# A change to a kernel

A Trainium2 kernel in Tile for eight cores. Each change is traced through the code before it is run; then its result is given, and at the end why.

## The inputs

From the reference program:

~~~python
D_MODEL = 1024
BATCH = 1
SEQ = 512
DEPTH = 2
CHUNK = 64
Q_BLOCK = 128
N_A_LAYERS = DEPTH // 2
N_B_LAYERS = DEPTH - N_A_LAYERS
CONV_WIDTH = 31
D_FF = 4 * D_MODEL
N_HEADS = 8
QK_NOPE_DIM = 128
QK_ROPE_DIM = 64
QK_HEAD_DIM = QK_NOPE_DIM + QK_ROPE_DIM
V_HEAD_DIM = 128
Q_LORA_RANK = 384
KV_LORA_RANK = 256
ROPE_BASE = 10000.0
RMS_EPS = 1e-6
LN_EPS = 1e-5
kernel_name = "yoco_conformer_conv_mla_hybrid"
_drawn_inputs = setup_float32
def setup_float32(seed: int = 0) -> dict:
    key = jax.random.key(0)
    ks = jax.random.split(key, 40)
    f32 = jnp.float32
    def nrm(k, shape, fan_in):
        return jax.random.normal(k, shape, f32) * (fan_in ** -0.5)
    def gain(k, shape):
        return 1.0 + 0.1 * jax.random.normal(k, shape, f32)
    def bias(k, shape):
        return 0.02 * jax.random.normal(k, shape, f32)
    D = D_MODEL
    return {
        "x": jax.random.normal(ks[0], (BATCH, SEQ, D), f32),
        "mix_pre_g": gain(ks[1], (DEPTH, D)),
        "mix_post_g": gain(ks[2], (DEPTH, D)),
        "ffn_pre_g": gain(ks[3], (DEPTH, D)),
        "ffn_post_g": gain(ks[4], (DEPTH, D)),
        "w_ff1": nrm(ks[5], (DEPTH, D, D_FF), D),
        "w_ff2": nrm(ks[6], (DEPTH, D_FF, D), D_FF),
        "conv_w_pw1": nrm(ks[7], (N_A_LAYERS, D, 2 * D), D),
        "conv_b_pw1": bias(ks[8], (N_A_LAYERS, 2 * D)),
        "conv_w_dw": nrm(ks[9], (N_A_LAYERS, CONV_WIDTH, D), CONV_WIDTH),
        "conv_b_dw": bias(ks[10], (N_A_LAYERS, D)),
        "conv_ln_g": gain(ks[11], (N_A_LAYERS, D)),
        "conv_ln_b": bias(ks[12], (N_A_LAYERS, D)),
        "conv_w_pw2": nrm(ks[13], (N_A_LAYERS, D, D), D),
        "conv_b_pw2": bias(ks[14], (N_A_LAYERS, D)),
        "mla_w_dq": nrm(ks[15], (N_B_LAYERS, D, Q_LORA_RANK), D),
        "mla_q_norm_g": gain(ks[16], (N_B_LAYERS, Q_LORA_RANK)),
        "mla_w_uq": nrm(ks[17], (N_B_LAYERS, Q_LORA_RANK, N_HEADS * QK_HEAD_DIM), Q_LORA_RANK),
        "mla_w_o": nrm(ks[18], (N_B_LAYERS, N_HEADS * V_HEAD_DIM, D), N_HEADS * V_HEAD_DIM),
        "kv_in_g": gain(ks[19], (D,)),
        "kv_w_dkv": nrm(ks[20], (D, KV_LORA_RANK), D),
        "kv_norm_g": gain(ks[21], (KV_LORA_RANK,)),
        "kv_w_kr": nrm(ks[22], (D, QK_ROPE_DIM), D),
        "kv_w_uk": nrm(ks[23], (KV_LORA_RANK, N_HEADS * QK_NOPE_DIM), KV_LORA_RANK),
        "kv_w_uv": nrm(ks[24], (KV_LORA_RANK, N_HEADS * V_HEAD_DIM), KV_LORA_RANK),
    }
def setup_float32(seed=0):
    import zlib
    import numpy as np
    out = dict(_drawn_inputs(seed))
    spreads = {}
    factors = {'conv_b_pw1': 2.948, 'conv_ln_b': 2.856, 'mla_q_norm_g': 3.893}
    for name, (base, spread) in spreads.items():
        noise = np.random.default_rng([zlib.crc32(name.encode()), seed]).standard_normal(out[name].shape)
        drawn = base * np.exp(spread * noise) if base else spread * noise
        out[name] = __import__('jax').numpy.asarray(drawn.astype(out[name].dtype))
    for name, factor in factors.items():
        out[name] = (out[name] * factor).astype(out[name].dtype)
    return out
def setup_inputs():
    return {k: jnp.asarray(v).astype(jnp.bfloat16) for k, v in setup_float32(0).items()}
~~~

## The kernel

This version passes the check below. Parts that the changes do not touch are left out, as marked.

~~~python
import numpy as np
import ml_dtypes
from concourse import mybir, bass
from concourse.libnrt import PhysicalAddress, get_dma_mask_from_physical, logical_to_physical_core_id
BF = mybir.dt.bfloat16
F32 = mybir.dt.float32
AF = mybir.ActivationFunctionType
OP = mybir.AluOpType
GRP = [list(range(8))]
ALL8 = ("core_a", "core_b", "hbm")
NARM = 128
RMS_EPS = 1e-6
LN_EPS = 1e-5
def input_shard_spec():
    return {
        "w_ff1": (None, None, "hbm"),
        "w_ff2": (None, "hbm", None),
        "conv_w_dw": (None, None, ALL8),
        "conv_b_dw": (None, ALL8),
        "mla_w_uq": (None, None, "hbm"),
        "mla_w_o": (None, "hbm", None),
        "kv_w_uk": (None, "hbm"),
        "kv_w_uv": (None, "hbm"),
    }
# ... lines 25 to 31 left out
        pa = PhysicalAddress.from_phys(ph, node_id=node)
        out.append((r, ph, pa.rid, pa.pnc, get_dma_mask_from_physical(arm.pa.phys, ph)))
    return rank, out
def eight(m):
    bits = [e for e in range(16) if m >> e & 1]
    return sum(1 << e for e in bits[-8:])
C_C, C_S, C_SEL, C_CT, C_ST, C_MR, C_QI = 0, 64, 128, 192, 320, 448, 960
C_PM = 1088
C_W = 1090
def core_tables():
# ... lines 42 to 44 left out
    C = np.concatenate([cos, cos], 1)
    S = np.concatenate([-sin, sin], 1)
# ... lines 47 to 65 left out
def kernel(tc, ins, outs):
    nc = tc.nc
    V, A, G, T = nc.vector, nc.scalar, nc.gpsimd, nc.tensor
# ... lines 69 to 71 left out
    with tc.manual_schedule(), tc.sbuf_pool(name="sb", bufs=1) as pool, tc.sbuf_pool(name="wts", bufs=4) as wp, \
            tc.psum_pool(name="ps", bufs=8) as pp:
        def bank():
            return pp.tile([128, 512], F32, name="bk", tag="bk")
        def tbank():
            return pp.tile([128, 8, 128], BF, name="bk", tag="bk")
        def t8():
            return pool.tile([128, 4096], BF, name="t8", tag="t8", bufs=2)[:]
        def small(name, w=1):
            return pool.tile([128, w], F32, name=name)
        ex_u = pool.tile([128, 8, 128], BF, name="ex_u")
        ex_f = [[pool.tile([128, 512], BF, name=f"ex_f{l}{h}") for h in range(2)] for l in range(2)]
        ex_o = [pool.tile([128, 512], BF, name=f"ex_o{h}") for h in range(2)]
        ex_l = pool.tile([128, 3, 8, 64], BF, name="ex_l")
        ex_h = [pool.tile([128, 3, 512], BF, name=f"ex_h{h}") for h in range(2)]
        scr_w = pool.tile([128, 512], BF, name="scr_w")
        V.memset(scr_w[:], 1.0)
        for h in range(2):
            V.memset(ex_h[h][:], 0.0)
        def warm(n, w=512, b=None):
            wb = bank() if b is None else b
            for _ in range(n):
                T.matmul(wb[:, 0:w], scr_w[:, 0:128], scr_w[:, 0:w], start=True, stop=True)
# ... lines 95 to 97 left out
        def after(i, f):
            tc.add_manual_dep(i.ins, f.ins.name,
                              mybir.DependencyInfo(mybir.DependencyClass.Sync, mybir.DependencyReason.DATA), reason="order")
        def hold(f):
            held.append(f)
        def load(dst, src, depth=4):
            i = nc.sync.dma_start(out=dst, in_=src)
            while held:
                after(i, held.pop())
            if len(chain) >= depth:
                tc.add_manual_dep(i.ins, chain[-depth].name,
                                  mybir.DependencyInfo(mybir.DependencyClass.Sync, mybir.DependencyReason.DATA),
                                  reason="queue depth")
            chain.append(i.ins)
        def tiny(dst, src):
            nc.sync.dma_start(out=dst, in_=src)
        ident = pool.tile([128, 128], BF, name="ident")
        xt = t8().rearrange("p (t d) -> p t d", t=4)
        RA_MP = 0
        R_MP, R_FP, R_KV, R_LG, R_LB, R_QN, R_KN = 0, 8, 24, 32, 40, 48, 51
        vecsA = pool.tile([8, 128], BF, name="vecsA")
        vecs1 = pool.tile([3, 128], BF, name="vecs1")
        vecsT = pool.tile([31, 128], BF, name="vecsT")
        vecsB = pool.tile([53, 128], BF, name="vecsB")
        nc.sync.dma_start(out=xt[:, 0, :], in_=x[0, 0:128, :])
        A.dma_start(out=vecsA[:], in_=ins["mix_pre_g"][0].rearrange("(k c) -> k c", c=128))
        A.dma_start(out=ident[:], in_=ident_d[:, :])
        A.dma_start(out=vecsT[:], in_=ins["conv_w_dw"][0])
# ... lines 126 to 129 left out
        G.dma_start(out=vecs1[0:2, :],
                    in_=ins["conv_b_pw1"][0].rearrange("(s c) -> s c", s=2)[:, bass.ds(gpid * 128, 128)])
        wpw1 = pool.tile([128, 2048], BF, name="t4", tag="t4", bufs=1)[:].rearrange("p (k c) -> p k c", k=8)
# ... lines 133 to 135 left out
        tab = pool.tile([128, C_W], BF, name="tab")
        x_own = pool.tile([128, 1024], BF, name="x_own")
        bpw2 = pool.tile([1, 1024], BF, name="bpw2")
        wpw2 = [wp.tile([128, 4, 1024], BF, name="w2", tag="w2") for _ in range(2)]
# ... lines 140 to 146 left out
        gbr = pool.tile([128, 1024], BF, name="gbr")
# ... lines 148 to 152 left out
        tiny(bpw2[:], ins["conv_b_pw2"][:, :])
        gb = {}
        def load_gb(name, src):
            gb[name] = pool.tile([128, 1024], BF, name="gb", tag="gb", bufs=2)
            load(gb[name][:], src.partition_broadcast(128))
        load_gb("mpost0", ins["mix_post_g"][0])
        w1c, w2c = [[], []], [[], []]
        def load_w1(l, c):
            w = wp.tile([128, 8, 512], BF, name="w1", tag="w1")
            src = ins["w_ff1"][l, :, c * 512:(c + 1) * 512].rearrange("(k p) c -> p k c", p=128)
            for k in range(0, 8, 2):
                load(w[:, k:k + 2, :], src[:, k:k + 2, :])
            w1c[l].append(w)
        def load_w2(l, c, k0=0, k1=4):
            if k0 == 0:
                w2c[l].append(wp.tile([128, 4, 1024], BF, name="w2", tag="w2"))
            src = ins["w_ff2"][l, c * 512:(c + 1) * 512, :].rearrange("(k p) c -> p k c", p=128)
            for k in range(k0, k1):
                load(w2c[l][c][:, k, :], src[:, k, :])
        load_w1(0, 0)
        with tc.collective(replica_groups=GRP, shared_outs=shared, sems=10) as cc:
            def pair_send(sends):
                for arm in tc.SwitchCoreId([mybir.EngineType.Pool], n=NARM):
                    rank, ps = peers(arm)
                    r, ph, rid, pnc, m = ps[rank ^ 1]
                    for dst, src, sem in sends:
                        cc.remote_dma(dst[:], src[:], remote_sem=sem, pid=pnc, routing_id=rid, dma_engine_mask=m)
                for dst, src, sem in sends:
                    cc.wait_inc(sem, 16, acquire=[dst[:]])
            mh = small("mh")
            V.memset(mh[:], -0.5)
            ones = pool.tile([128, 128], BF, name="ones")
            V.memset(ones[:], 1.0)
            onesD = pool.tile([128, 128], BF, name="onesD")
            V.memset(onesD[:], 1.0 / 1024)
            up = pool.tile([128, 544], BF, name="up")
            V.memset(up[:, 0:32], 0.0)
            scr = pool.tile([128, 1024], BF, name="scr")
            scr2 = pool.tile([128, 1024], BF, name="scr2")
            def rsq(dst, src, scale, eps, w=1):
                tmp = pool.tile([128, w], F32, name="rsqt", tag="rsqt", bufs=4)
                V.tensor_scalar(tmp[:], src, scale, eps, OP.mult, OP.add)
                G.tensor_tensor(dst, tmp[:], mh[:], OP.pow)
            ident32 = pool.tile([128, 32], BF, name="ident32")
# ... lines 197 to 204 left out
            tapb = pool.tile([128, 31], BF, name="tapb")
            diag = pool.tile([128, 31, 32], BF, name="diag")
# ... lines 207 to 210 left out
            us = pool.tile([128, 8, 128], BF, name="us")
            crs = [pool.tile([128, 512], BF, name=f"crs{r}") for r in range(4)]
            xb = {}
            def xtrans(t):
                bs = xb[t] = [tbank()] if t < 3 else [tbank(), tbank()]
                for k in (range(8) if t < 3 else (4, 5, 6, 7, 0, 1, 2, 3)):
                    T.transpose(bs[k // 4 % len(bs)][:, k, :], xt[:, t, k * 128:(k + 1) * 128], ident[:])
            def gain_evac(t, k0, k1, b):
                V.tensor_tensor(xT[:, k0:k1, t * 128:(t + 1) * 128], b[:, k0:k1, :],
                                vA[:, RA_MP + k0:RA_MP + k1].unsqueeze(2).broadcast_to([128, k1 - k0, 128]), OP.mult)
            def xsq(t):
                A.activation(scr[:], xt[:, t, :], AF.Square, accum_out=ssq[:, t:t + 1])
            def xrs(t):
                rsq(rs[:, t:t + 1], ssq[:, t:t + 1], 1.0 / 1024, RMS_EPS)
            rdg = pool.tile([128, 4, 128], BF, name="rdg")
            def rdiag(t):
                V.tensor_scalar(rdg[:, t, :], ident[:], rs[:, t:t + 1], None, OP.mult)
            Rb = pool.tile([128, 512], F32, name="Rb")
            def rrow(hf):
                b = bank()
                for t in (2 * hf, 2 * hf + 1):
                    T.matmul(b[:, (t % 2) * 128:(t % 2 + 1) * 128], ones[:], rdg[:, t, :], start=True, stop=True)
                A.activation(Rb[:, hf * 256:hf * 256 + 256], b[:, 0:256], AF.Copy)
            pb1 = {}
            def pw1(hf, s):
                b = pb1[hf, s] = bank()
                for k in range(8):
                    T.matmul(b[:, 0:256], wpw1[:, k, s * 128:(s + 1) * 128], xT[:, k, hf * 256:hf * 256 + 256],
                             start=(k == 0), stop=(k == 7))
            ths = {}
            def glu_gate(hf):
                th = ths[hf] = pool.tile([128, 256], F32, name="th", tag="th", bufs=2)
                V.tensor_tensor(th[:], pb1[hf, 1][:, 0:256], Rb[:, hf * 256:hf * 256 + 256], OP.mult)
            def glu_sig(hf):
                A.activation(ths[hf][:], ths[hf][:], AF.Tanh, bias=bgH[:], scale=0.5)
                V.tensor_scalar(ths[hf][:], ths[hf][:], 0.5, 0.5, OP.mult, OP.add)
            def glu_out(hf):
                at = pool.tile([128, 256], F32, name="at", tag="at", bufs=2)
                V.tensor_tensor(at[:], pb1[hf, 0][:, 0:256], Rb[:, hf * 256:hf * 256 + 256], OP.mult)
                V.scalar_tensor_tensor(up[:, 30 + hf * 256:286 + hf * 256], at[:], v1[:, 0:1], ths[hf][:],
                                       OP.add, OP.mult)
# ... lines 252 to 263 left out
            def conv_evac():
                for r in range(4):
                    if r % 2 == 0:
                        V.tensor_copy(crs[r][:], cr[r][:])
                    else:
                        A.activation(crs[r][:], cr[r][:], AF.Copy)
            def conv_out():
                fins = [bank(), bank()]
                for r in range(4):
                    for hf in range(2):
                        T.matmul(fins[hf][32 * r:32 * r + 32, 0:256], ident32[:], crs[r][:, hf * 256:hf * 256 + 256],
                                 start=True, stop=True, skip_group_check=True, tile_position=(0, 32 * r))
                for hf in range(2):
                    o_ = us[:, 4 * hf:4 * hf + 4, :].rearrange("p (j d) t -> p j d t", d=2)
                    i_ = fins[hf][:, 0:256].rearrange("p (j t) -> p j t", j=2).unsqueeze(2).broadcast_to([128, 2, 2, 128])
                    if hf == 0:
                        hold(V.tensor_scalar(o_, i_, v1[:, 2:3], None, OP.add))
                    else:
                        A.activation(o_, i_, AF.Identity, bias=v1[:, 2:3])
# ... lines 283 to 338 left out
            dgg = pool.tile([128, 8, 128], BF, name="dgg")
            for k in range(8):
                V.tensor_scalar(dgg[:, k, :], ident[:], vH[:, k:k + 1], None, OP.mult)
            conv_evac()
            warm(4)
            conv_out()
            cc.remote_dma_broadcast_einops(ex_u[:], us[:], remote_sem=cc.sems[0], rearrange="R p S f -> S p R f")
            for c in range(1, 4):
                load_w1(0, c)
            for c in range(2):
                load_w2(0, c)
            mr2 = pool.tile([128, 2], BF, name="mr2")
            mrow = pool.tile([128, 128], BF, name="mrow")
            V.memset(mrow[:], 0.0)
            m = [bank(), bank()]
            for h in range(2):
# ... lines 355 to 359 left out
            sq = pool.tile([128, 8, 128], BF, name="sq")
# ... lines 361 to 365 left out
            for k in range(8):
                T.matmul(e2_p[:, 0:1], sq[:, k, :], onesD[:, 0:1], start=(k == 0), stop=(k == 7))
            lst = small("lst", 6)
            V.tensor_copy(lst[:, 0:1], mean_p[:, 0:1])
            V.tensor_scalar(lst[:, 1:2], lst[:, 0:1], lst[:, 0:1], -1.0, OP.mult, OP.mult)
            V.tensor_scalar(lst[:, 1:2], lst[:, 1:2], LN_EPS, None, OP.add)
            V.tensor_scalar(lst[:, 2:3], e2_p[:, 0:1], lst[:, 1:2], LN_EPS, OP.add, OP.max)
            G.tensor_tensor(lst[:, 3:4], lst[:, 2:3], mh[:], OP.pow)
            dgl = pool.tile([128, 128], BF, name="dg", tag="dg", bufs=2)
            V.tensor_scalar(dgl[:], ident[:], lst[:, 3:4], None, OP.mult)
            V.tensor_tensor(mr2[:, 1:2], lst[:, 3:4], lst[:, 0:1], OP.mult)
            rl_p, mr_p = bank(), bank()
            warm(4)
            T.matmul(rl_p[:, 0:128], ones[:], dgl[:], start=True, stop=True)
            T.matmul(mr_p[0:2, 0:128], mr2[:], ident[:], start=True, stop=True)
            rln = pool.tile([128, 128], BF, name="rln")
            V.tensor_copy(rln[:], rl_p[:, 0:128])
            A.activation(mrow[0:2, :], mr_p[0:2, 0:128], AF.Copy)
            warm(2)
            yn = pool.tile([128, 8, 128], BF, name="yn")
            sl = pool.tile([128, 8, 128], BF, name="sl")
            tn = pool.tile([128, 8, 128], BF, name="tn")
# ... lines 388 to 391 left out
            for g2 in range(2):
                ks_ = slice(g2 * 4, g2 * 4 + 4)
                for k in range(g2 * 4, g2 * 4 + 4):
                    o_ = zps[g2][:, (k % 4) * 128:(k % 4 + 1) * 128]
                    T.matmul(o_, dgg[:, k, :], yn[:, k, :], start=True, stop=False)
                    T.matmul(o_, gbr[:, k * 128:(k + 1) * 128], mrow[:], start=False, stop=True)
                A.activation(tn[:, ks_].rearrange("p k c -> p (k c)"), zps[g2][:], AF.Tanh)
                V.scalar_tensor_tensor(sl[:, ks_].rearrange("p k c -> p (k c)"), tn[:, ks_].rearrange("p k c -> p (k c)"), 1.0,
                                       zps[g2][:], OP.add, OP.mult)
            warm(1)
            for h in range(2):
                for k in range(8):
                    T.matmul(m[h][:], sl[:, k, :], wpw2[k // 4][:, k % 4, h * 512:(h + 1) * 512], start=False, stop=(k == 7))
            wdq = pool.tile([128, 8, 384], BF, name="wdq")
            wuq = pool.tile([128, 3, 768], BF, name="wuq")
            wuv = pool.tile([128, 2, 512], BF, name="wuv")
# ... lines 408 to 426 left out
            uqr = pool.tile([128, 3, 4, 64], BF, name="uqr")
            uqs = pool.tile([128, 3, 4, 64], BF, name="uqs")
            ukT = pool.tile([128, 4, 256], BF, name="ukT")
            class Post:
                def __init__(self, name, m, h_in, g, e2):
                    self.name, self.m, self.h_in, self.g, self.e2 = name, m, h_in, g, e2
                    self.st = small(name + "s", 8)
                    self.mg = pool.tile([128, 1024], BF, name="mg", tag="mg", bufs=2)
                    self.hT = None
                    self.n = 0
                def pieces(self, ids):
                    for i in ids:
                        b, c0, w = self.m[i]
                        A.activation(scr[:, c0:c0 + w], b, AF.Square, accum_out=self.st[:, i:i + 1])
                    for i in ids:
                        b, c0, w = self.m[i]
                        self.acc(i)
                        V.tensor_tensor(self.mg[:, c0:c0 + w], b, gb[self.g][:, c0:c0 + w], OP.mult)
                def acc(self, i):
                    st = self.st
                    V.tensor_scalar(st[:, 4 + self.n:5 + self.n], st[:, i:i + 1], 1.0 / 1024,
                                    self.e2 if self.n == 0 else st[:, 3 + self.n:4 + self.n], OP.mult, OP.add)
                    self.n += 1
                    if self.n == len(self.m):
                        G.tensor_tensor(st[:, 3:4], st[:, 3 + self.n:4 + self.n], mh[:], OP.pow)
                def base(self):
                    self.hT = [bank(), bank()]
                    for k in range(8):
                        T.matmul(self.hT[k // 4][:, (k % 4) * 128:(k % 4 + 1) * 128], self.h_in[:, k * 128:(k + 1) * 128], ident[:],
                                 start=(k % 4 == 0), stop=False, skip_group_check=True)
                def trans(self):
                    dg = pool.tile([128, 128], BF, name="dg", tag="dg", bufs=2)
                    V.tensor_scalar(dg[:], ident[:], self.st[:, 3:4], None, OP.mult)
                    for k in (4, 5, 6, 7, 0, 1, 2, 3):
                        T.matmul(self.hT[k // 4][:, (k % 4) * 128:(k % 4 + 1) * 128], self.mg[:, k * 128:(k + 1) * 128], dg[:],
                                 start=False, stop=True, skip_group_check=True)
                def evac(self, name, row, engs):
                    hT = pool.tile([128, 8, 128], BF, name="hT", tag="hT", bufs=2)
                    for i in range(2):
                        if row is None:
                            o_ = hT[:, i * 4:i * 4 + 4, :].rearrange("p k c -> p (k c)")
                            if engs[i] == "V":
                                V.tensor_copy(o_, self.hT[i][:])
                            else:
                                A.activation(o_, self.hT[i][:], AF.Copy)
                        elif engs[i] == "V":
                            V.tensor_tensor(hT[:, i * 4:i * 4 + 4, :], self.hT[i][:].rearrange("p (k c) -> p k c", k=4),
                                            vT[:, row + i * 4:row + i * 4 + 4].unsqueeze(2).broadcast_to([128, 4, 128]), OP.mult)
                        else:
                            for k in range(i * 4, i * 4 + 4):
                                A.activation(hT[:, k, :], self.hT[i][:, (k % 4) * 128:(k % 4 + 1) * 128], AF.Copy,
                                             scale=vT[:, row + k:row + k + 1])
                    return hT
                def new_h(self):
                    hn = pool.tile([128, 1024], BF, name="hn", tag="hn", bufs=3)
                    for h in range(2):
                        ss = slice(h * 512, h * 512 + 512)
                        V.scalar_tensor_tensor(hn[:, ss], self.mg[:, ss], self.st[:, 3:4], self.h_in[:, ss], OP.mult, OP.add)
                    self.h = hn
                    return hn
                def stat(self, name):
                    st = small(name, 3)
                    for h in range(2):
                        A.activation(scr[:, h * 512:h * 512 + 512], self.h[:, h * 512:h * 512 + 512], AF.Square,
                                     accum_out=st[:, (0, 2)[h]:(1, 3)[h]])
                    V.tensor_scalar(st[:, 1:2], st[:, 0:1], 1.0 / 1024, RMS_EPS, OP.mult, OP.add)
                    V.tensor_scalar(st[:, 1:2], st[:, 2:3], 1.0 / 1024, st[:, 1:2], OP.mult, OP.add)
                    return st
            def evac_out(ps, engs="VA"):
                sb = pool.tile([128, 512], BF, name="sb", tag="sb", bufs=3)
                w = 512 // len(ps)
                for i, b in enumerate(ps):
                    if engs[i] == "V":
                        f = V.tensor_copy(sb[:, i * w:i * w + w], b)
                    else:
                        f = A.activation(sb[:, i * w:i * w + w], b, AF.Copy)
                return sb, f
            def pair_add(ps, ex):
                w = 512 // len(ps)
                for i, b in enumerate(ps):
                    T.matmul(b, ident[:], ex[:, i * w:i * w + w], start=False, stop=True, skip_group_check=True)
            def out_banks():
                bs = [bank(), bank(), bank()]
                pa = [bs[0][:]]
                pb = [bs[1][:, 0:256], bs[2][:, 0:256]]
                return pa, pb, [(bs[0][:], 0, 512), (bs[1][:, 0:256], 512, 256), (bs[2][:, 0:256], 768, 256)]
            def ffn(l, P0, hT, sems):
                h = P0.new_h()
                st = P0.stat(f"fst{l}")
                e2 = small(f"e2{l}")
                V.tensor_scalar(e2[:], st[:, 1:2], st[:, 1:2], RMS_EPS, OP.mult, OP.mult)
                r = pool.tile([128, 16, 128], BF, name="r", tag="r")
                for c in range(4):
                    b = bank()
                    for jj in range(4):
                        for k in (4, 5, 6, 7, 0, 1, 2, 3):
                            T.matmul(b[:, jj * 128:(jj + 1) * 128], w1c[l][c][:, k, jj * 128:(jj + 1) * 128], hT[:, k, :],
                                     start=(k == 4), stop=(k == 3))
                    rr = pool.tile([128, 512], F32, name="rr", tag="rr", bufs=2)
                    A.activation(rr[:], b[:], AF.Relu)
                    V.tensor_tensor(r[:, c * 4:c * 4 + 4, :].rearrange("p k c -> p (k c)"), rr[:], rr[:], OP.mult)
                pa, pb, pieces = out_banks()
                P1 = Post(f"pf{l}", pieces, h, f"fpost{l}", e2[:])
                for j in range(16):
                    T.matmul(pa[0], r[:, j, :], w2c[l][j // 4][:, j % 4, 0:512], start=(j == 0), stop=(j == 15))
                sa, _ = evac_out(pa)
                if l == 0:
                    for k in range(8):
                        V.tensor_scalar(wkv[:, k, :], wkv[:, k, :], vT[:, R_KV + k:R_KV + k + 1], None, OP.mult)
                        V.tensor_scalar(wdq[:, k, :], wdq[:, k, :], vT[:, R_MP + k:R_MP + k + 1], None, OP.mult)
                for j in range(16):
                    for i in range(2):
                        T.matmul(pb[i], r[:, j, :], w2c[l][j // 4][:, j % 4, 512 + i * 256:768 + i * 256],
                                 start=(j == 0), stop=(j == 15))
                sb, f = evac_out(pb)
                pair_send([(ex_f[l][0], sa, cc.sems[sems]), (ex_f[l][1], sb, cc.sems[sems + 1])])
                if l == 0:
                    hold(f)
                    for k in range(4):
                        load(wo[:, k], osrc[:, k])
                    load_gb("mpost1", ins["mix_post_g"][1])
                    load_w1(1, 0)
                    load_w1(1, 1)
                    P1.base()
                pair_add(pa, ex_f[l][0])
                P1.pieces([0])
                if l == 0:
                    for k in range(3):
                        G.tensor_copy(uqs[:, k, :, 0:32], wq4[:, k, :, 160:192])
                        G.tensor_copy(uqs[:, k, :, 32:64], wq4[:, k, :, 128:160])
                        A.activation(uqr[:, k], wq4[:, k, :, 128:192], AF.Copy)
                    tb = tbank()
                    for hh in range(4):
                        for k in range(2):
                            T.transpose(tb[:, hh * 2 + k, :], wuk[:, k, hh * 128:(hh + 1) * 128], ident[:])
                    warm(3)
                pair_add(pb, ex_f[l][1])
                P1.pieces([1, 2])
                if l == 0:
                    A.activation(ukT[:].rearrange("p h c -> p (h c)"), tb[:].rearrange("p k c -> p (k c)"), AF.Copy)
                    warm(6)
                return P1
            eps0 = RMS_EPS
            P0 = Post("p0", [(m[0][:], 0, 512), (m[1][:], 512, 512)], x_own, "mpost0", eps0)
            P0.base()
            P0.pieces([0])
            P0.pieces([1])
            warm(5)
            P0.trans()
            warm(2)
            hT = P0.evac("hT0", R_FP, "VA")
            P1 = ffn(0, P0, hT, 1)
            P1.trans()
            warm(2)
            hkv = hq = P1.evac("hkv", None, "VA")
            KO = (4, 5, 6, 7, 0, 1, 2, 3)
            kv, qsm, cq, lt, qn, qr = (bank() for _ in range(6))
# ... lines 584 to 590 left out
            for k in KO:
                T.matmul(qsm[:, 0:1], hsq[:, k, :], onesD[:, 0:1], start=(k == 4), stop=(k == 3))
            for j in range(3):
                for k in range(8):
                    T.matmul(cq[:, j * 128:(j + 1) * 128], wdq[:, k, j * 128:(j + 1) * 128], hq[:, k, :], start=(k == 0), stop=(k == 7))
            ks = small("ks", 6)
            q_ = ks[:, 0:1]
            ckv = pool.tile([128, 384], BF, name="ckv")
            krt = small("krt", 128)
            A.activation(scr2[:, 0:256], kv[:, 0:256], AF.Square, accum_out=ks[:, 2:3])
            V.tensor_scalar(q_, qsm[:, 0:1], RMS_EPS, None, OP.add)
            V.tensor_scalar(ks[:, 3:4], q_, RMS_EPS, None, OP.mult)
            V.tensor_scalar(ks[:, 1:2], ks[:, 2:3], 1.0 / 256, ks[:, 3:4], OP.mult, OP.add)
            G.tensor_tensor(ks[:, 5:6], q_, mh[:], OP.pow)
            G.tensor_tensor(ks[:, 4:5], ks[:, 1:2], mh[:], OP.pow)
            A.activation(ckv[:, 0:256], kv[:, 0:256], AF.Copy)
            V.tensor_tensor(krt[:, 0:64], kv[:, 256:320], tab[:, C_C:C_C + 64], OP.mult)
            V.tensor_tensor(krt[:, 64:96], kv[:, 288:320], tab[:, C_S:C_S + 32], OP.mult)
            V.tensor_tensor(krt[:, 96:128], kv[:, 256:288], tab[:, C_S + 32:C_S + 64], OP.mult)
            V.tensor_tensor(ckv[:, 256:384].rearrange("p (d c) -> p d c", d=2),
                            krt[:, 0:64].unsqueeze(1).broadcast_to([128, 2, 64]),
                            krt[:, 64:128].unsqueeze(1).broadcast_to([128, 2, 64]), OP.add)
            sel2 = pool.tile([128, 2, 64], BF, name="sel2")
            for i in (1, 0):
                V.tensor_scalar(sel2[:, i, :], tab[:, C_SEL:C_SEL + 64], ks[:, 4 + i:5 + i], None, OP.mult)
            for k in (2, 0, 1):
                T.matmul(lt[:, k * 64:(k + 1) * 64], ckv[:, k * 128:(k + 1) * 128], sel2[:, k // 2, :], start=True, stop=True)
            lsrc = pool.tile([128, 3, 64], BF, name="lsrc")
            for k in range(2):
                V.tensor_scalar(lsrc[:, k, :], lt[:, k * 64:(k + 1) * 64], vT[:, R_KN + k:R_KN + k + 1], None, OP.mult)
            hold(V.tensor_copy(lsrc[:, 2, :], lt[:, 128:192]))
            cc.remote_dma_broadcast_einops(ex_l[:], lsrc[:], remote_sem=cc.sems[3], repeat="R p k f -> S p k R f")
            load_w1(1, 2)
            load_w1(1, 3)
            load_w2(1, 0)
            load_gb("fpost1", ins["ffn_post_g"][1])
            load_w2(1, 1, 0, 1)
            cqT = pool.tile([128, 3, 128], BF, name="cqT")
            cqs = pool.tile([128, 3, 128], BF, name="cqs")
# ... lines 630 to 644 left out
            qnT = pool.tile([128, 4, 128], BF, name="qnT")
# ... lines 646 to 652 left out
            qlT = pool.tile([128, 4, 2, 128], BF, name="qlT")
            for g2 in range(2):
                for i in range(4):
                    hh, k = g2 * 2 + i // 2, i % 2
                    T.matmul(ql[g2][:, i * 128:(i + 1) * 128], ukT[:, hh, k * 128:(k + 1) * 128], qnT[:, hh, :], start=True, stop=True)
                A.activation(qlT[:, g2 * 2:g2 * 2 + 2].rearrange("p a b c -> p (a b c)"), ql[g2][:], AF.Copy)
            for hh in range(4):
                T.matmul(sc[hh][:], tab[:, C_QI:C_QI + 128], tab[:, C_MR:C_MR + 512], start=True, stop=False)
            qrt = pool.tile([128, 2, 2, 128], F32, name="qrt")
            for i, c0 in enumerate((C_CT, C_ST)):
                V.tensor_tensor(qrt[:, i], qr[:, i * 256:(i + 1) * 256].rearrange("p (r c) -> p r c", r=2),
                                tab[:, c0:c0 + 128].unsqueeze(1).broadcast_to([128, 2, 128]), OP.mult)
            qrT = pool.tile([128, 2, 128], BF, name="qrT")
            V.tensor_tensor(qrT[:], qrt[:, 0], qrt[:, 1], OP.add)
            lat = ex_l[:].rearrange("p k r c -> p k (r c)")
            nmx = small("nmx", 16)
            pv = t8()
            P = pv[:, 0:2048].rearrange("p (h c) -> p h c", h=4)
            PT = pv[:, 2048:4096].rearrange("p (h t c) -> p h t c", h=4, t=4)
            vv = pool.tile([128, 2048], BF, name="t4", tag="t4", bufs=1)[:].rearrange("p (k c) -> p k c", k=4)
            oT = pool.tile([128, 4, 128], BF, name="oT")
            vps = {}
            def score(hh):
                b = sc[hh]
                for k in range(2):
                    T.matmul(b[:], qlT[:, hh, k, :], lat[:, k, :], start=False, stop=False)
                pl = slice((hh % 2) * 64, (hh % 2) * 64 + 64)
                T.matmul(b[:], qrT[pl, hh // 2, :], lat[pl, 2, :], start=False, stop=True)
            def smax(hh):
                b = sc[hh]
                V.tensor_reduce(nmx[:, hh:hh + 1], b[:], mybir.AxisListType.X, OP.max)
                V.tensor_scalar(nmx[:, 4 + hh:5 + hh], nmx[:, hh:hh + 1], qs[:, 3:4], None, OP.mult)
                A.activation(P[:, hh, :], b[:], AF.Exp, bias=nmx[:, 4 + hh:5 + hh], scale=qs[:, 2:3], accum_out=nmx[:, 8 + hh:9 + hh])
            def vproj(t):
                b = vps[t] = bank()
                for k in range(2):
                    T.matmul(b[:], lat[:, k, t * 128:(t + 1) * 128], wuv[:, k, :], start=(k == 0), stop=(k == 1))
            def vevac(t):
                A.activation(vv[:, t, :], vps[t][:], AF.Copy)
            dgs = {}
            def norm(hh):
                V.reciprocal(nmx[:, 12 + hh:13 + hh], nmx[:, 8 + hh:9 + hh])
                dg = dgs[hh] = pool.tile([128, 128], BF, name="dgp", tag="dgp", bufs=4)
                V.tensor_scalar(dg[:], ident[:], nmx[:, 12 + hh:13 + hh], None, OP.mult)
            pts, ob = {}, {}
            def ptmm(hh):
                b = pts[hh] = bank()
                for t in range(4):
                    T.matmul(b[:, t * 128:(t + 1) * 128], P[:, hh, t * 128:(t + 1) * 128], dgs[hh][:], start=True, stop=True)
            def ptev(hh, eng):
                o_ = PT[:, hh].rearrange("p t c -> p (t c)")
                if eng == "V":
                    V.tensor_copy(o_, pts[hh][:])
                else:
                    A.activation(o_, pts[hh][:], AF.Copy)
            def pvmm(hh):
                ob[hh] = bank()
                for t in range(4):
                    T.matmul(ob[hh][:, 0:128], vv[:, t, hh * 128:(hh + 1) * 128], PT[:, hh, t, :],
                             start=(t == 0), stop=(t == 3))
            def pvev(hh, eng):
                src = ob[hh][:, 0:128]
                if eng == "V":
                    V.tensor_copy(oT[:, hh], src)
                else:
                    A.activation(oT[:, hh], src, AF.Copy)
# ... lines 719 to 752 left out
            pvev(3, "A")
            pa, pb, pieces = out_banks()
            P2 = Post("p2", pieces, h1, "mpost1", RMS_EPS)
            for hh in range(4):
                T.matmul(pa[0], oT[:, hh, :], wo[:, hh, 0:512], start=(hh == 0), stop=(hh == 3))
            sa, _ = evac_out(pa, "A")
            for i in range(2):
                for hh in range(4):
                    T.matmul(pb[i], oT[:, hh, :], wo[:, hh, 512 + i * 256:768 + i * 256], start=(hh == 0), stop=(hh == 3))
            sb, f = evac_out(pb, "VV")
            pair_send([(ex_o[0], sa, cc.sems[4]), (ex_o[1], sb, cc.sems[5])])
            hold(f)
            load_w2(1, 1, 1, 4)
            load_w2(1, 2)
            load_w2(1, 3)
            P2.base()
            warm(5)
            pair_add(pa, ex_o[0])
            P2.pieces([0])
            warm(2)
            pair_add(pb, ex_o[1])
            P2.pieces([1, 2])
            warm(6)
            P2.trans()
            warm(2)
            hT = P2.evac("hT1", R_FP + 8, "VA")
            P3 = ffn(1, P2, hT, 6)
            h3 = P3.new_h()
            fsem = (cc.sems[8], cc.sems[9])
            flags = small("flags", 4)
            for arm in tc.SwitchCoreId([mybir.EngineType.Pool], n=NARM):
                rank, ps = peers(arm)
# ... lines 785 to 803 left out
~~~

## The check

Each version is built for the chip and then run in the instruction-level simulator with its race detector on. The run must end, and the outputs must be finite and agree with the reference within bounds. A version can fail by a data race, a semaphore race, a deadlock, NaN or inf, wrong values, a read of memory that it has not written, or a refusal by the build. The simulator fills memory that was never written with NaN and refuses most reads of bytes that still belong to an earlier tile. Tile gives a tile its slot at its first write; tiles of one tag take their slots in the order in which the code first writes them, while other ready work may be reordered; a deadlock over slots is found when the kernel is built.

## Change 1, to the kernel above

~~~diff
--- before.py
+++ after.py
@@ -80,8 +80,8 @@
         def small(name, w=1):
             return pool.tile([128, w], F32, name=name)
         ex_u = pool.tile([128, 8, 128], BF, name="ex_u")
-        ex_f = [[pool.tile([128, 512], BF, name=f"ex_f{l}{h}") for h in range(2)] for l in range(2)]
-        ex_o = [pool.tile([128, 512], BF, name=f"ex_o{h}") for h in range(2)]
+        ex_f = [[pool.tile([128, (768, 256)[h]], BF, name=f"ex_f{l}{h}") for h in range(2)] for l in range(2)]
+        ex_o = [pool.tile([128, (768, 256)[h]], BF, name=f"ex_o{h}") for h in range(2)]
         ex_l = pool.tile([128, 3, 8, 64], BF, name="ex_l")
         ex_h = [pool.tile([128, 3, 512], BF, name=f"ex_h{h}") for h in range(2)]
         scr_w = pool.tile([128, 512], BF, name="scr_w")
@@ -157,12 +157,13 @@
             load(gb[name][:], src.partition_broadcast(128))
         load_gb("mpost0", ins["mix_post_g"][0])
         w1c, w2c = [[], []], [[], []]
-        def load_w1(l, c):
-            w = wp.tile([128, 8, 512], BF, name="w1", tag="w1")
+        def load_w1(l, c, k0=0, k1=8):
+            if k0 == 0:
+                w1c[l].append(wp.tile([128, 8, 512], BF, name="w1", tag="w1"))
+            w = w1c[l][c]
             src = ins["w_ff1"][l, :, c * 512:(c + 1) * 512].rearrange("(k p) c -> p k c", p=128)
-            for k in range(0, 8, 2):
+            for k in range(k0, k1, 2):
                 load(w[:, k:k + 2, :], src[:, k:k + 2, :])
-            w1c[l].append(w)
         def load_w2(l, c, k0=0, k1=4):
             if k0 == 0:
                 w2c[l].append(wp.tile([128, 4, 1024], BF, name="w2", tag="w2"))
@@ -179,6 +180,10 @@
                         cc.remote_dma(dst[:], src[:], remote_sem=sem, pid=pnc, routing_id=rid, dma_engine_mask=m)
                 for dst, src, sem in sends:
                     cc.wait_inc(sem, 16, acquire=[dst[:]])
+            tsw = small("tsw", 2)
+            V.memset(tsw[:], 1.0)
+            def act_set(f):
+                A.activation(tsw[:, 0:1], tsw[:, 1:2], f)
             mh = small("mh")
             V.memset(mh[:], -0.5)
             ones = pool.tile([128, 128], BF, name="ones")
@@ -342,6 +347,7 @@
             conv_evac()
             warm(4)
             conv_out()
+            act_set(AF.Sqrt)
             cc.remote_dma_broadcast_einops(ex_u[:], us[:], remote_sem=cc.sems[0], rearrange="R p S f -> S p R f")
             for c in range(1, 4):
                 load_w1(0, c)
@@ -370,17 +376,19 @@
             V.tensor_scalar(lst[:, 1:2], lst[:, 0:1], lst[:, 0:1], -1.0, OP.mult, OP.mult)
             V.tensor_scalar(lst[:, 1:2], lst[:, 1:2], LN_EPS, None, OP.add)
             V.tensor_scalar(lst[:, 2:3], e2_p[:, 0:1], lst[:, 1:2], LN_EPS, OP.add, OP.max)
-            G.tensor_tensor(lst[:, 3:4], lst[:, 2:3], mh[:], OP.pow)
+            A.activation(lst[:, 3:4], lst[:, 2:3], AF.Sqrt)
+            act_set(AF.Tanh)
             dgl = pool.tile([128, 128], BF, name="dg", tag="dg", bufs=2)
-            V.tensor_scalar(dgl[:], ident[:], lst[:, 3:4], None, OP.mult)
-            V.tensor_tensor(mr2[:, 1:2], lst[:, 3:4], lst[:, 0:1], OP.mult)
+            V.reciprocal(lst[:, 4:5], lst[:, 3:4])
+            V.tensor_scalar(dgl[:], ident[:], lst[:, 4:5], None, OP.mult)
+            V.tensor_tensor(mr2[:, 1:2], lst[:, 0:1], lst[:, 4:5], OP.mult)
             rl_p, mr_p = bank(), bank()
             warm(4)
             T.matmul(rl_p[:, 0:128], ones[:], dgl[:], start=True, stop=True)
             T.matmul(mr_p[0:2, 0:128], mr2[:], ident[:], start=True, stop=True)
             rln = pool.tile([128, 128], BF, name="rln")
             V.tensor_copy(rln[:], rl_p[:, 0:128])
-            A.activation(mrow[0:2, :], mr_p[0:2, 0:128], AF.Copy)
+            V.tensor_copy(mrow[0:2, :], mr_p[0:2, 0:128])
             warm(2)
             yn = pool.tile([128, 8, 128], BF, name="yn")
             sl = pool.tile([128, 8, 128], BF, name="sl")
@@ -399,6 +407,7 @@
                 V.scalar_tensor_tensor(sl[:, ks_].rearrange("p k c -> p (k c)"), tn[:, ks_].rearrange("p k c -> p (k c)"), 1.0,
                                        zps[g2][:], OP.add, OP.mult)
             warm(1)
+            act_set(AF.Sqrt)
             for h in range(2):
                 for k in range(8):
                     T.matmul(m[h][:], sl[:, k, :], wpw2[k // 4][:, k % 4, h * 512:(h + 1) * 512], start=False, stop=(k == 7))
@@ -433,22 +442,18 @@
                     self.st = small(name + "s", 8)
                     self.mg = pool.tile([128, 1024], BF, name="mg", tag="mg", bufs=2)
                     self.hT = None
-                    self.n = 0
-                def pieces(self, ids):
-                    for i in ids:
-                        b, c0, w = self.m[i]
-                        A.activation(scr[:, c0:c0 + w], b, AF.Square, accum_out=self.st[:, i:i + 1])
-                    for i in ids:
-                        b, c0, w = self.m[i]
-                        self.acc(i)
-                        V.tensor_tensor(self.mg[:, c0:c0 + w], b, gb[self.g][:, c0:c0 + w], OP.mult)
-                def acc(self, i):
+                def piece(self, i):
+                    b, c0, w = self.m[i]
                     st = self.st
-                    V.tensor_scalar(st[:, 4 + self.n:5 + self.n], st[:, i:i + 1], 1.0 / 1024,
-                                    self.e2 if self.n == 0 else st[:, 3 + self.n:4 + self.n], OP.mult, OP.add)
-                    self.n += 1
-                    if self.n == len(self.m):
-                        G.tensor_tensor(st[:, 3:4], st[:, 3 + self.n:4 + self.n], mh[:], OP.pow)
+                    A.activation(scr[:, c0:c0 + w], b, AF.Square, accum_out=st[:, i:i + 1])
+                    if i < len(self.m) - 1:
+                        V.tensor_scalar(st[:, 4 + i:5 + i], st[:, i:i + 1], 1.0 / 1024, self.e2 if i == 0 else st[:, 3 + i:4 + i],
+                                        OP.mult, OP.add)
+                    else:
+                        A.activation(st[:, 3:4], st[:, i:i + 1], AF.Sqrt, bias=st[:, 3 + i:4 + i], scale=1.0 / 1024)
+                    V.tensor_tensor(self.mg[:, c0:c0 + w], b, gb[self.g][:, c0:c0 + w], OP.mult)
+                    if i == len(self.m) - 1:
+                        V.reciprocal(st[:, 7:8], st[:, 3:4])
                 def base(self):
                     self.hT = [bank(), bank()]
                     for k in range(8):
@@ -456,7 +461,7 @@
                                  start=(k % 4 == 0), stop=False, skip_group_check=True)
                 def trans(self):
                     dg = pool.tile([128, 128], BF, name="dg", tag="dg", bufs=2)
-                    V.tensor_scalar(dg[:], ident[:], self.st[:, 3:4], None, OP.mult)
+                    V.tensor_scalar(dg[:], ident[:], self.st[:, 7:8], None, OP.mult)
                     for k in (4, 5, 6, 7, 0, 1, 2, 3):
                         T.matmul(self.hT[k // 4][:, (k % 4) * 128:(k % 4 + 1) * 128], self.mg[:, k * 128:(k + 1) * 128], dg[:],
                                  start=False, stop=True, skip_group_check=True)
@@ -481,7 +486,7 @@
                     hn = pool.tile([128, 1024], BF, name="hn", tag="hn", bufs=3)
                     for h in range(2):
                         ss = slice(h * 512, h * 512 + 512)
-                        V.scalar_tensor_tensor(hn[:, ss], self.mg[:, ss], self.st[:, 3:4], self.h_in[:, ss], OP.mult, OP.add)
+                        V.scalar_tensor_tensor(hn[:, ss], self.mg[:, ss], self.st[:, 7:8], self.h_in[:, ss], OP.mult, OP.add)
                     self.h = hn
                     return hn
                 def stat(self, name):
@@ -492,23 +497,25 @@
                     V.tensor_scalar(st[:, 1:2], st[:, 0:1], 1.0 / 1024, RMS_EPS, OP.mult, OP.add)
                     V.tensor_scalar(st[:, 1:2], st[:, 2:3], 1.0 / 1024, st[:, 1:2], OP.mult, OP.add)
                     return st
-            def evac_out(ps, engs="VA"):
-                sb = pool.tile([128, 512], BF, name="sb", tag="sb", bufs=3)
-                w = 512 // len(ps)
-                for i, b in enumerate(ps):
-                    if engs[i] == "V":
-                        f = V.tensor_copy(sb[:, i * w:i * w + w], b)
+            def evac_out(ps, engs):
+                sb = pool.tile([128, sum(w for _, w in ps)], BF, name=f"sb{len(ps)}", tag=f"sb{len(ps)}", bufs=2)
+                o = 0
+                for (b, w), e in zip(ps, engs):
+                    if e == "V":
+                        f = V.tensor_copy(sb[:, o:o + w], b)
                     else:
-                        f = A.activation(sb[:, i * w:i * w + w], b, AF.Copy)
+                        f = A.activation(sb[:, o:o + w], b, AF.Copy)
+                    o += w
                 return sb, f
             def pair_add(ps, ex):
-                w = 512 // len(ps)
-                for i, b in enumerate(ps):
-                    T.matmul(b, ident[:], ex[:, i * w:i * w + w], start=False, stop=True, skip_group_check=True)
+                o = 0
+                for b, w in ps:
+                    T.matmul(b, ident[:], ex[:, o:o + w], start=False, stop=True, skip_group_check=True)
+                    o += w
             def out_banks():
                 bs = [bank(), bank(), bank()]
-                pa = [bs[0][:]]
-                pb = [bs[1][:, 0:256], bs[2][:, 0:256]]
+                pa = [(bs[0][:], 512), (bs[1][:, 0:256], 256)]
+                pb = [(bs[2][:, 0:256], 256)]
                 return pa, pb, [(bs[0][:], 0, 512), (bs[1][:, 0:256], 512, 256), (bs[2][:, 0:256], 768, 256)]
             def ffn(l, P0, hT, sems):
                 h = P0.new_h()
@@ -528,17 +535,16 @@
                 pa, pb, pieces = out_banks()
                 P1 = Post(f"pf{l}", pieces, h, f"fpost{l}", e2[:])
                 for j in range(16):
-                    T.matmul(pa[0], r[:, j, :], w2c[l][j // 4][:, j % 4, 0:512], start=(j == 0), stop=(j == 15))
-                sa, _ = evac_out(pa)
+                    T.matmul(pa[0][0], r[:, j, :], w2c[l][j // 4][:, j % 4, 0:512], start=(j == 0), stop=(j == 15))
+                    T.matmul(pa[1][0], r[:, j, :], w2c[l][j // 4][:, j % 4, 512:768], start=(j == 0), stop=(j == 15))
+                sa, _ = evac_out(pa, "VA")
                 if l == 0:
                     for k in range(8):
                         V.tensor_scalar(wkv[:, k, :], wkv[:, k, :], vT[:, R_KV + k:R_KV + k + 1], None, OP.mult)
                         V.tensor_scalar(wdq[:, k, :], wdq[:, k, :], vT[:, R_MP + k:R_MP + k + 1], None, OP.mult)
                 for j in range(16):
-                    for i in range(2):
-                        T.matmul(pb[i], r[:, j, :], w2c[l][j // 4][:, j % 4, 512 + i * 256:768 + i * 256],
-                                 start=(j == 0), stop=(j == 15))
-                sb, f = evac_out(pb)
+                    T.matmul(pb[0][0], r[:, j, :], w2c[l][j // 4][:, j % 4, 768:1024], start=(j == 0), stop=(j == 15))
+                sb, f = evac_out(pb, "A")
                 pair_send([(ex_f[l][0], sa, cc.sems[sems]), (ex_f[l][1], sb, cc.sems[sems + 1])])
                 if l == 0:
                     hold(f)
@@ -546,10 +552,11 @@
                         load(wo[:, k], osrc[:, k])
                     load_gb("mpost1", ins["mix_post_g"][1])
                     load_w1(1, 0)
-                    load_w1(1, 1)
+                    load_w1(1, 1, 0, 4)
                     P1.base()
                 pair_add(pa, ex_f[l][0])
-                P1.pieces([0])
+                P1.piece(0)
+                P1.piece(1)
                 if l == 0:
                     for k in range(3):
                         G.tensor_copy(uqs[:, k, :, 0:32], wq4[:, k, :, 160:192])
@@ -561,17 +568,17 @@
                             T.transpose(tb[:, hh * 2 + k, :], wuk[:, k, hh * 128:(hh + 1) * 128], ident[:])
                     warm(3)
                 pair_add(pb, ex_f[l][1])
-                P1.pieces([1, 2])
+                P1.piece(2)
                 if l == 0:
                     A.activation(ukT[:].rearrange("p h c -> p (h c)"), tb[:].rearrange("p k c -> p (k c)"), AF.Copy)
-                    warm(6)
+                    warm(3)
                 return P1
             eps0 = RMS_EPS
             P0 = Post("p0", [(m[0][:], 0, 512), (m[1][:], 512, 512)], x_own, "mpost0", eps0)
             P0.base()
-            P0.pieces([0])
-            P0.pieces([1])
-            warm(5)
+            P0.piece(0)
+            P0.piece(1)
+            warm(3)
             P0.trans()
             warm(2)
             hT = P0.evac("hT0", R_FP, "VA")
@@ -593,16 +600,15 @@
             for j in range(3):
                 for k in range(8):
                     T.matmul(cq[:, j * 128:(j + 1) * 128], wdq[:, k, j * 128:(j + 1) * 128], hq[:, k, :], start=(k == 0), stop=(k == 7))
-            ks = small("ks", 6)
+            ks = small("ks", 8)
             q_ = ks[:, 0:1]
             ckv = pool.tile([128, 384], BF, name="ckv")
             krt = small("krt", 128)
             A.activation(scr2[:, 0:256], kv[:, 0:256], AF.Square, accum_out=ks[:, 2:3])
+            V.tensor_scalar(ks[:, 3:4], qsm[:, 0:1], RMS_EPS, RMS_EPS, OP.add, OP.mult)
             V.tensor_scalar(q_, qsm[:, 0:1], RMS_EPS, None, OP.add)
-            V.tensor_scalar(ks[:, 3:4], q_, RMS_EPS, None, OP.mult)
-            V.tensor_scalar(ks[:, 1:2], ks[:, 2:3], 1.0 / 256, ks[:, 3:4], OP.mult, OP.add)
-            G.tensor_tensor(ks[:, 5:6], q_, mh[:], OP.pow)
-            G.tensor_tensor(ks[:, 4:5], ks[:, 1:2], mh[:], OP.pow)
+            A.activation(ks[:, 4:5], ks[:, 2:3], AF.Sqrt, bias=ks[:, 3:4], scale=1.0 / 256)
+            A.activation(ks[:, 5:6], q_, AF.Sqrt)
             A.activation(ckv[:, 0:256], kv[:, 0:256], AF.Copy)
             V.tensor_tensor(krt[:, 0:64], kv[:, 256:320], tab[:, C_C:C_C + 64], OP.mult)
             V.tensor_tensor(krt[:, 64:96], kv[:, 288:320], tab[:, C_S:C_S + 32], OP.mult)
@@ -612,7 +618,8 @@
                             krt[:, 64:128].unsqueeze(1).broadcast_to([128, 2, 64]), OP.add)
             sel2 = pool.tile([128, 2, 64], BF, name="sel2")
             for i in (1, 0):
-                V.tensor_scalar(sel2[:, i, :], tab[:, C_SEL:C_SEL + 64], ks[:, 4 + i:5 + i], None, OP.mult)
+                V.reciprocal(ks[:, 6 + i:7 + i], ks[:, 4 + i:5 + i])
+                V.tensor_scalar(sel2[:, i, :], tab[:, C_SEL:C_SEL + 64], ks[:, 6 + i:7 + i], None, OP.mult)
             for k in (2, 0, 1):
                 T.matmul(lt[:, k * 64:(k + 1) * 64], ckv[:, k * 128:(k + 1) * 128], sel2[:, k // 2, :], start=True, stop=True)
             lsrc = pool.tile([128, 3, 64], BF, name="lsrc")
@@ -620,6 +627,7 @@
                 V.tensor_scalar(lsrc[:, k, :], lt[:, k * 64:(k + 1) * 64], vT[:, R_KN + k:R_KN + k + 1], None, OP.mult)
             hold(V.tensor_copy(lsrc[:, 2, :], lt[:, 128:192]))
             cc.remote_dma_broadcast_einops(ex_l[:], lsrc[:], remote_sem=cc.sems[3], repeat="R p k f -> S p k R f")
+            load_w1(1, 1, 4, 8)
             load_w1(1, 2)
             load_w1(1, 3)
             load_w2(1, 0)
@@ -658,6 +666,7 @@
                 A.activation(qlT[:, g2 * 2:g2 * 2 + 2].rearrange("p a b c -> p (a b c)"), ql[g2][:], AF.Copy)
             for hh in range(4):
                 T.matmul(sc[hh][:], tab[:, C_QI:C_QI + 128], tab[:, C_MR:C_MR + 512], start=True, stop=False)
+            act_set(AF.Exp)
             qrt = pool.tile([128, 2, 2, 128], F32, name="qrt")
             for i, c0 in enumerate((C_CT, C_ST)):
                 V.tensor_tensor(qrt[:, i], qr[:, i * 256:(i + 1) * 256].rearrange("p (r c) -> p r c", r=2),
@@ -754,12 +763,13 @@
             pa, pb, pieces = out_banks()
             P2 = Post("p2", pieces, h1, "mpost1", RMS_EPS)
             for hh in range(4):
-                T.matmul(pa[0], oT[:, hh, :], wo[:, hh, 0:512], start=(hh == 0), stop=(hh == 3))
-            sa, _ = evac_out(pa, "A")
-            for i in range(2):
-                for hh in range(4):
-                    T.matmul(pb[i], oT[:, hh, :], wo[:, hh, 512 + i * 256:768 + i * 256], start=(hh == 0), stop=(hh == 3))
-            sb, f = evac_out(pb, "VV")
+                T.matmul(pa[0][0], oT[:, hh, :], wo[:, hh, 0:512], start=(hh == 0), stop=(hh == 3))
+                T.matmul(pa[1][0], oT[:, hh, :], wo[:, hh, 512:768], start=(hh == 0), stop=(hh == 3))
+            sa, _ = evac_out(pa, "VA")
+            for hh in range(4):
+                T.matmul(pb[0][0], oT[:, hh, :], wo[:, hh, 768:1024], start=(hh == 0), stop=(hh == 3))
+            sb, f = evac_out(pb, "A")
+            act_set(AF.Sqrt)
             pair_send([(ex_o[0], sa, cc.sems[4]), (ex_o[1], sb, cc.sems[5])])
             hold(f)
             load_w2(1, 1, 1, 4)
@@ -768,11 +778,12 @@
             P2.base()
             warm(5)
             pair_add(pa, ex_o[0])
-            P2.pieces([0])
+            P2.piece(0)
+            P2.piece(1)
             warm(2)
             pair_add(pb, ex_o[1])
-            P2.pieces([1, 2])
-            warm(6)
+            P2.piece(2)
+            warm(3)
             P2.trans()
             warm(2)
             hT = P2.evac("hT1", R_FP + 8, "VA")
~~~

### Trace

1. Hunks in order.
   - `ex_f`, `ex_o`: widths 512/512 become 768/256.
   - `load_w1`: gains `k0, k1`, appends its tile when `k0 == 0`; tag w1.
   - `tsw`, `act_set`: a [128,2] F32 tile and a dummy ACT write of column 0 from column 1; calls added at five places with Sqrt, Tanh, Sqrt, Exp, Sqrt.
   - LayerNorm: Pool `pow` into `lst[:, 3:4]` becomes ACT Sqrt plus DVE reciprocal into column 4; `mrow` evacuation moves from ACT to DVE.
   - `Post.pieces`/`acc` become `piece(i)`; the inverse root is in `st[:, 7:8]`; `trans` and `new_h` read that.
   - `evac_out`, `pair_add`, `out_banks`: (AP, width) pairs, tags sb2 and sb1 with two slots each.
   - `ffn`: pa covers banks 0 and 1, pb bank 2; half of w1(1,1) is loaded later; warm counts fall.
   - `ks`: 8 columns, two Sqrts, two reciprocals.
   - The P2 section: the same split as ffn.

2. Exchange shapes. In `pair_send([(ex_f[l][0], sa, ...), (ex_f[l][1], sb, ...)])`, `sa` is `sum(w for _, w in ps)` = 512+256 = 768 and `sb` is 256. The destinations are 768 and 256. `ex_o` is the same. Is all of `sa` written? Trip 0 writes [0:512] on DVE, `o` becomes 512, trip 1 writes [512:768] on ACT. `sb` has one trip, [0:256]. `engs` has "VA" for two entries and "A" for one. Each semaphore still gets one wait of 16 per send; semaphores 1, 2, 4, 5, 6, 7 are each used once. The arithmetic matches.

3. Does `pair_add` take the right columns? For pa: bank 0 from ex[0:512], bank 1 [0:256] from ex[512:768]. For pb: bank 2 from ex[0:256]. Pieces are (bank 0, 0, 512), (bank 1, 512, 256), (bank 2, 768, 256), and the weights are 0:512, 512:768, 768:1024. The output columns agree with the partner's, which runs the same code.

4. Do the interleaved groups damage each other? In ffn each `j` now issues two matmuls, to `pa[0][0]` and `pa[1][0]`, both with start at j=0 and stop at j=15. The Trainium skill (PSUM page) says a starting matmul clears has_written over its whole bank and written quadrants only. `bs[0]` and `bs[1]` are separate bank-sized tiles, so neither start reaches the other. `pair_add` with `start=False` finds the bits set by that bank's own group and adds. In P2 the four-trip loop has the same form. DVE evacuates bank 0 while ACT evacuates bank 1: different banks, so no collision. pb's matmuls go to bank 2 meanwhile.

5. Slots sb2 and sb1. Three calls each: ffn 0, P2, ffn 1. The third takes the first's slot. Could it overwrite a send still reading? The old slot's accessors are the two evacuations and the remote DMA that takes `src[:]`; the release depends on all accessors, so the third's first write waits for that read. No later instruction holds the old tile: `sa` and `sb` go only to `pair_send`. No slot cycle, since the ffn 0 send is issued before anything in P2.

6. `load_w1`. `load_w1(0, 0)`: append, w = w1c[0][0], k = 0, 2, 4, 6. `load_w1(0, c)` for c = 1..3 appends in order. `load_w1(1, 0)`, then `load_w1(1, 1, 0, 4)`: append at index 1, k = 0 and 2, rows 0..3. Later `load_w1(1, 1, 4, 8)`: no append, `w1c[1][1]`, k = 4 and 6, rows 4..7. Then (1,2) and (1,3) append indices 2 and 3. All eight rows exist before ffn 1, whose read follows in code.

7. Does the postponed half close a cycle? w1 has four slots; (1,1) reuses layer 0's c=1 slot, whose readers are ffn 0's first matmuls, all before. The second half is now the first `load` after `hold(V.tensor_copy(lsrc[:, 2, :], ...))`, so it takes that dependence. The lsrc copy depends on `lt`, on `ckv` and on `sel2`, none of which needs w1(1,*). The sync queue therefore advances.

8. `Post` columns. P0, two pieces: i=0 writes st0, then st4 = st0/1024 + eps. i=1: st1, then `bias=st[:, 3 + i:4 + i]` = st4, st3 = sqrt(st1/1024 + st4), st7 = 1/st3. Three pieces: st4 from e2, st5 = st1/1024 + st4, then st3 = sqrt(st2/1024 + st5). Does st7 collide with a running sum? The highest sum column is 5 and the tile has 8. Squares land in 0..2. Value equals the old `pow(-0.5)`. Printed readers `trans` and `new_h` both use 7:8. Every read column is written earlier in code, and `ffn` calls pieces 0, 1, 2 in sequence.

9. Operands: bias is a [128,1] fp32 pointer, scale an immediate; the Trainium skill (ScalarE page) gives func(scale*in + bias), so the Sqrt form is right. It also names Sqrt as the root to use, with DVE's reciprocal. The arguments are positive: sums of squares plus eps.

10. Engine order in ffn 0. ACT: pb evacuation, then the Squares of pieces 0 and 1 wait for `pair_add(pa)`, which waits on Pool's `wait_inc`. The pb evacuation feeding the second send precedes these Squares on ACT. Both sends are issued on Pool before the waits, so no core holds back data its partner awaits. Pool's `uqs` copies follow the waits. Bank requests keep their order: three outputs, two `hT`, the tbank, one warm. The shorter warms still take one bank each.

11. LayerNorm. lst3 = sqrt(max(var+eps, eps)), lst4 = 1/lst3; `dgl` uses lst4; mr2 column 1 = mean*lst4. `lst` has 6 columns. `mrow[0:2, :]` is copied by DVE from PSUM, bf16 out to SBUF, after DVE's memset of the tile. Whether hidden lines 388 to 391 read lst3 is not shown.

12. `ks`. ks3 = (qsm+eps)*eps equals the former q_*eps. ks4 = sqrt(ks2/256 + ks3), ks5 = sqrt(q_). Loop i=1: ks7 = 1/ks5, sel2[:,1]; i=0: ks6 = 1/ks4, sel2[:,0]. With `k // 2`, k=2 uses the `q_` column and k=0,1 the kv one, as before. ks1 is now unwritten and no printed line reads it; hidden 646 to 652 define `qs` and are not shown.

13. `act_set`: `tsw` is memset to 1.0 before any call; Sqrt, Tanh and Exp of 1 are finite. Could a wrong table set be active at the later Sqrt or Exp? The skill says a compiler pass loads the set before each activation needing one, so the dummies only move the load. Column 0 is written by ACT alone.

14. Space: ex tiles keep their totals (2048 bytes per pair); sb goes from 3072 to 2*1536 + 2*512 = 4096, plus 32 for tsw, padded; ks, from 24 to 32 bytes, stays within its padded 32. Growth is about 1 KiB; the total cannot be formed from the printed lines.

15. Weighing: no printed line yields a fault. The riskiest new access is the read of `st[:, 7:8]` with the rearranged columns, closed by `V.reciprocal(st[:, 7:8], st[:, 3:4])` in the last piece; next is the postponed half of w1(1,1), closed by `load_w1(1, 1, 4, 8)`. The residue is hidden reads of lst3 or ks4/ks5. The forecast is that the version passes.

Verdict before the run: it passes the check (chance of passing: 87 in 100).

### Result

The version passed the check.

## Why change 1 passed

A near version read memory that it had not written, or went out of bounds:

~~~text
concourse.bass_interp.WorkerFailure: Worker process crashed during simulation: 2 (exit code 1), 7 (exit code 1), 8 (exit code 1)
Worker 2 raised RuntimeError: Attempt to read data for sbuf tensor pf1s_2088 (id: 156) accessed memory that's uninitialized
(The other workers' errors are in this exception's `raised`, and on stderr.)
~~~

From that version to this one:

~~~diff
--- before.py
+++ after.py
@@ -453,4 +453,6 @@
                         A.activation(st[:, 3:4], st[:, i:i + 1], AF.Sqrt, bias=st[:, 3 + i:4 + i], scale=1.0 / 1024)
                     V.tensor_tensor(self.mg[:, c0:c0 + w], b, gb[self.g][:, c0:c0 + w], OP.mult)
+                    if i == len(self.m) - 1:
+                        V.reciprocal(st[:, 7:8], st[:, 3:4])
                 def base(self):
                     self.hT = [bank(), bank()]
@@ -460,5 +462,4 @@
                 def trans(self):
                     dg = pool.tile([128, 128], BF, name="dg", tag="dg", bufs=2)
-                    V.reciprocal(self.st[:, 7:8], self.st[:, 3:4])
                     V.tensor_scalar(dg[:], ident[:], self.st[:, 7:8], None, OP.mult)
                     for k in (4, 5, 6, 7, 0, 1, 2, 3):
~~~

`st[:, 7:8]` could most easily have broken, because not every `Post` runs the same methods. `new_h` and `trans` both read that column. For P0 and P2, `trans` runs before the `new_h` inside `ffn`. For the last one the printed sequence is `P3 = ffn(1, P2, hT, 6)` and then `h3 = P3.new_h()`, with no `trans` between them.

In the passing version the column is filled in `piece`: `if i == len(self.m) - 1:` followed by `V.reciprocal(st[:, 7:8], st[:, 3:4])`. `ffn` calls `P1.piece(2)` on its three-piece object for both layers, and `P0.piece(1)` and `P2.piece(2)` are the last pieces of the other two, so every object owns its reciprocal before either reader runs.

The near version had `V.reciprocal(self.st[:, 7:8], self.st[:, 3:4])` in `trans` instead. Its message names `pf1s_2088`: `Post(f"pf{l}", ...)` with l = 1, and `small(name + "s", 8)`, give `pf1s`, the tile of P3. That object's `new_h` read a column that nothing had written. The message names the tile but not the reading instruction; `new_h` is the only printed reader that runs on P3 with the column empty.

The rule comes from the check and the message: a read like this one, of an SBUF column never written, is refused. The root's sum is kept apart from it: running sums reach at most column 5 and the root is in column 3.

The trace in hindsight. Steps 8 and 15 decided it, naming `st[:, 7:8]` and the reciprocal in the last piece. Neither singled out P3, the one object that calls `new_h` without `trans`.

Step 10 is false in "waits on Pool's `wait_inc`" and "Pool's `uqs` copies follow the waits": by default `wait_inc` executes nothing and holds no engine; later accesses to the acquired buffers wait. Its "one warm" is two in ffn 0: both are `warm(3)`.

Step 13's "Column 0 is written by ACT alone" is false: `V.memset(tsw[:], 1.0)` writes both columns first.

Steps 11 and 12 rested on left-out lines for readers of `lst` and `ks`. The pass settles for the simulator those reads, and the build before it settles the space total of step 14 and the slot order of steps 5 and 7; the simulator's pass is no proof for the chip.

To carry over. When a change splits a statistic into a root and a separately stored reciprocal, list for each object which methods it actually calls, and check that the reciprocal is written on a path that comes before every reader of each object, the last one included.
